# A change to a kernel

A Trainium2 kernel in Tile. Each change is traced through the code before it is run; then its result is given, and at the end why.

## The inputs

From the reference program:

~~~python
D_MODEL = 1024
BATCH = 1
SEQ = 128
DEPTH = 2
DEC_BATCH = 1
DEC_SEQ = 512
PAST_LEN = 128
N_GROUPS = 4
GROUP_W = D_MODEL // N_GROUPS
HEAD_DIM = 64
CONV_CH = GROUP_W
CONV_WIDTH = 3
SGU_W = GROUP_W
SGU_HEADS = SGU_W // HEAD_DIM
CHUNK = 128
MLA_HEADS = 4
MLA_NOPE = 64
MLA_ROPE = 32
MLA_V = GROUP_W // MLA_HEADS
MLA_Q_LORA = D_MODEL // 4
MLA_KV_LORA = D_MODEL // 8
SWA_HEADS = GROUP_W // HEAD_DIM
SWA_KV_HEADS = 2
SWA_GROUP = SWA_HEADS // SWA_KV_HEADS
SWA_WINDOW = 128
SWA_BLOCK = 128
Q_BLOCK = 128
MLP_HIDDEN = 4 * D_MODEL
GRID_W = 64
ROPE_THETA = 10000.0
EPS = 1e-6
N_MOD = 6
IN_COLS = 3 * CONV_CH + 2 * SGU_W + MLA_Q_LORA + MLA_KV_LORA + MLA_ROPE + (SWA_HEADS + 2 * SWA_KV_HEADS) * HEAD_DIM
MLA_SCALE = (MLA_NOPE + MLA_ROPE) ** -0.5
SWA_SCALE = HEAD_DIM ** -0.5
NEG_INF = -1e30
kernel_name = 'hybrid_flow_prefix_step'
~~~

The reference program's inputs, by name, type and shape:

~~~text
x_prompt: float32 [1, 128, 1024]
x_sample: float32 [1, 512, 1024]
cache_mla_ckv: float32 [1, 2, 128, 128]
cache_mla_kpe: float32 [1, 2, 128, 32]
cache_swa_k: float32 [1, 2, 128, 2, 64]
cache_swa_v: float32 [1, 2, 128, 2, 64]
c: float32 [1, 1024]
c_ctx: float32 [1024]
w_ada: float32 [2, 1024, 6144]
b_ada: float32 [2, 6144]
norm1: float32 [2, 1024]
norm2: float32 [2, 1024]
w_in: float32 [2, 1024, 2208]
conv_w: float32 [2, 3, 256]
sgu_norm: float32 [2, 256]
sgu_w: float32 [2, 4, 128, 128]
sgu_b: float32 [2, 4, 128]
mla_q_norm: float32 [2, 256]
mla_w_q_up: float32 [2, 256, 384]
mla_kv_norm: float32 [2, 128]
mla_w_kv_up: float32 [2, 128, 512]
swa_sink: float32 [2, 4]
w_out: float32 [2, 1024, 1024]
mlp_w1: float32 [2, 1024, 4096]
mlp_w2: float32 [2, 4096, 1024]
final_norm: float32 [1024]
~~~

## The kernel

This version passes the check below. Parts that the changes do not touch are left out, as marked.

~~~python
from contextlib import ExitStack
import numpy as np
import concourse.bass as bass
import concourse.tile as tile
from concourse import mybir
from concourse._compat import with_exitstack
from concourse.masks import make_identity
F32 = mybir.dt.float32
F32R = mybir.dt.float32r
BF16 = mybir.dt.bfloat16
AF = mybir.ActivationFunctionType
ALU = mybir.AluOpType
AX = mybir.AxisListType
PSUM = bass.MemoryType.PSUM
D = 1024
KT = 8
LAT = 512
CTX = 128
TOK = LAT + CTX
DEPTH = 2
HID = 4096
EPS = 1e-6
MLA_SCALE = 96 ** -0.5
SWA_SCALE = 0.125
GELU_C = 0.044715
ADA_PLAN = ((4, 4, 4), 1, (0,) * 8, (1,1,1,0,0,0,0,0))
K_FIRST = (0, 1, 2, 3, 6, 7, 4, 5)
NB = 4
POOLED = (0, 1, 2, 3)
C1 = ((1, 1), )
C2 = ((1, 1, 0), (1, 0, 0))
SIDE = ()
ORDER2 = ("sgu", "up", "ckv", "cq", "kpe", "k", "q", "v")
GELU_S = float(np.sqrt(2.0 / np.pi))
HALVES = ((0, 384), (384, 256))
REGIONS = (((0, 384, 0),), ((384, 128, 0), (512, 128, 1)))
U_SQ, U_SK, U_AC, U_AX, U_AB = 0, 2, 3, 5, 7
U_W1 = 9
U_W2 = 41
N_UNITS = 73
V_BADA, V_N1, V_N2, V_QN, V_CW, V_SB, V_END = 0, 48, 56, 64, 66, 72, 76
R_KV, R_SG, R_SINK, R_END = 0, 128, 384, 388
@with_exitstack
def step_kernel(ctx, tc, xT, wf, wt, wt3, wo1, wo2, wq, wkvs, wada, wnat, wnat2, vec, rows, fnorm, cvec, cache, kpec,
                masks, rope_s, rope_q, rope_k, o_y, o_ckv, o_kpe, o_k, o_v):
    nc = tc.nc
    const = ctx.enter_context(tc.tile_pool(name="const", bufs=1))
    lay = ctx.enter_context(tc.tile_pool(name="lay", bufs=1))
    pool_a = ctx.enter_context(tc.tile_pool(name="pa", bufs=12))
    pool_b = ctx.enter_context(tc.tile_pool(name="pb", bufs=6))
    pool_p = ctx.enter_context(tc.tile_pool(name="pp", bufs=5))
    pool_t = ctx.enter_context(tc.tile_pool(name="pt", bufs=3))
    rawp = ctx.enter_context(tc.tile_pool(name="raw", bufs=3))
    hlp = ctx.enter_context(tc.tile_pool(name="hl", bufs=4))
    t2 = ctx.enter_context(tc.tile_pool(name="t2", bufs=3))
    sm = ctx.enter_context(tc.tile_pool(name="sm", bufs=2))
    mm = ctx.enter_context(tc.tile_pool(name="mm", bufs=2, space=PSUM))
    fl = ctx.enter_context(tc.tile_pool(name="fl", bufs=2, space=PSUM))
    s2 = ctx.enter_context(tc.tile_pool(name="s2", bufs=2, space=PSUM))
    uid = [0]
    def nm(s):
        uid[0] += 1
        return f"{s}_{uid[0]}"
    turn = [0]
    def bank(s="bk", which=None):
        if which is None:
            which = turn[0]
            turn[0] ^= 1
        return (mm, fl)[which].tile([128, 512], F32, tag=("mm", "fl")[which], name=nm(s))
    def bank2(s="bk2"):
        return s2.tile([128, 2, 512], F32, tag="s2", name=nm(s))
    def ta(shape, s, dt=F32R):
        return pool_a.tile(shape, dt, tag="a", name=nm(s))
    def tb(shape, s, dt=F32R):
        return pool_b.tile(shape, dt, tag="b", name=nm(s))
    def tp(shape, s):
        return pool_p.tile(shape, F32, tag="p", name=nm(s))
    def tt(shape, s, dt=F32R):
        return pool_t.tile(shape, dt, tag="t", name=nm(s))
    def pair():
        return [ta([128, 2, TOK], "y") for _ in range(2)]
    def tmp2(shape, s):
        return t2.tile(shape, F32, tag="t2", name=nm(s))
    def f(ap):
        return ap.bitcast(F32)
    x = const.tile([128, KT, TOK], F32, name="x")
    cb = const.tile([128, 2, D], F32, name="cb")
    cs = const.tile([128, 2, KT], F32, name="cs")
    nc.sync.dma_start(out=cs, in_=cvec)
    vecs = []
    for l in range(DEPTH):
        vecs.append(const.tile([128, V_END], F32, name=f"vec{l}"))
# ... lines 93 to 95 left out
    ident = const.tile([128, 128], F32, name="ident")
    make_identity(nc, ident)
    ones = const.tile([128, 1], F32, name="ones")
    nc.vector.memset(ones, 1.0)
    mhalf = const.tile([128, 8], F32, name="mhalf")
    nc.gpsimd.memset(mhalf, -0.5)
    fn = const.tile([128, KT], F32, name="fn")
    msk = const.tile([128, 768], BF16, name="msk")
    rq = const.tile([128, TOK], F32, name="rq")
    def late_consts():
        wide = tt([128, 768], "wide", F32)
        nc.sync.dma_start(out=wide, in_=masks)
        nc.vector.tensor_copy(msk, wide)
        nc.sync.dma_start(out=vecs[1], in_=vec[1])
        nc.sync.dma_start(out=rq, in_=rope_q)
        nc.sync.dma_start(out=fn, in_=fnorm)
    ce = const.tile([128, 2, KT], F32, name="ce")
# ... lines 113 to 116 left out
    def broadcast_c():
        for g in range(2):
            for j in range(2):
                ps = bank("cb")
                for i in range(4):
                    k = 4 * j + i
                    nc.tensor.matmul(ps[:, 128 * i:128 * (i + 1)], lhsT=cs[:, g, k:k + 1].to_broadcast([128, 128]),
                                     rhs=ident, start=True, stop=True)
                nc.scalar.copy(cb[:, g, 512 * j:512 * (j + 1)], ps)
    modt = [const.tile([128, 2, 48], F32, name=f"mod{l}") for l in range(DEPTH)]
    mods = [[modt[l][:, g, :] for g in range(2)] for l in range(DEPTH)]
    gains = [[[const.tile([128, KT], F32, name=f"gain{l}{g}{n}") for n in range(2)] for g in range(2)]
             for l in range(DEPTH)]
    def ada_tile(l, ct, pool=None):
        raw = pool([128, D], "adaw", F32) if pool else rawp.tile([128, D], F32, tag="raw", name=nm("adaw"))
        nc.sync.dma_start(out=raw, in_=wada[l, ct])
        junk = bank2("junk").rearrange("p a b -> p (a b)")
        for g in range(2):
            nc.vector.tensor_tensor_reduce(
                out=raw if g else junk, in0=raw, in1=cb[:, g, :], op0=ALU.mult, op1=ALU.add, scale=1.0,
                scalar=vecs[l][:, V_BADA + ct:V_BADA + ct + 1], accum_out=mods[l][g][:, ct:ct + 1])
        v, k = divmod(ct, KT)
        if v in (1, 4):
            gain(l, v // 4, k, 1)
    def gain(l, n, k, w):
        base, c0 = (V_N1, V_N2)[n], (KT, 4 * KT)[n] + k
        for g in range(2):
            nc.vector.scalar_tensor_tensor(
                out=gains[l][g][n][:, k:k + w], in0=mods[l][g][:, c0:c0 + w], scalar=1.0,
                in1=vecs[l][:, base + k:base + k + w], op0=ALU.add, op1=ALU.mult)
    class AdaRows:
        def __init__(self, k0, nk):
            self.k0, self.nk = k0, nk
            self.ps = bank2("adar") if nk == 4 else bank("adar").rearrange("p (v n) -> p v n", v=2)
        def step(self, k, raw):
            w = 128 * self.nk
            for v in range(2):
                nc.tensor.matmul(self.ps[0:2, v, :], lhsT=cs[:, :, k], rhs=raw[:, w * v:w * v + w],
                                 start=(k == 0 and (v == 0 or self.nk == 4)),
                                 stop=(k == KT - 1 and (v == 1 or self.nk == 4)))
        def finish(self):
            k0, nk = self.k0, self.nk
            r = ta([128, 2, 128 * nk], "adas", F32)
            nc.scalar.copy(r[0:2], self.ps[0:2])
            pt = bank("adat")
            for v in range(2):
                for k in range(nk):
                    c0 = 2 * (nk * v + k)
                    nc.tensor.transpose(pt[:, c0:c0 + 2], r[0:2, v, 128 * k:128 * k + 128], ident[0:2, 0:2])
            for v in range(2):
                c0 = KT * v + k0
                nc.vector.tensor_tensor(
                    out=modt[0][:, :, c0:c0 + nk].rearrange("p g k -> p k g"),
                    in0=pt[:, 2 * nk * v:2 * nk * (v + 1)].rearrange("p (k g) -> p k g", g=2),
                    in1=vecs[0][:, V_BADA + c0:V_BADA + c0 + nk].unsqueeze(2).to_broadcast([128, nk, 2]), op=ALU.add)
            gain(0, 0, k0, nk)
    def ada_stream():
        for v in range(2, 6):
            for k in range(KT):
                yield 0, v * KT + k
        for ct in range(48):
            yield 1, ct
    ada_it = ada_stream()
    ada_block = [0]
    def ada_steps(n, pool=None):
        for _ in range(n):
            t = next(ada_it, None)
            if t is not None:
                ada_tile(*t, pool)
    def load_unit(src, n=1024, pool=False):
        raw = rawp.tile([128, 1024], F32, tag="raw", name=nm("raw"))
        nc.sync.dma_start(out=raw[:, :n], in_=src)
        hl = hlp.tile([128, 2, 1024], F32R, tag="hl", name=nm("hl"))
        nc.scalar.copy(hl[:, 0, :n], raw[:, :n])
        (nc.gpsimd if pool else nc.vector).tensor_sub(hl[:, 1, :n], raw[:, :n], f(hl[:, 0, :n]))
        return hl
    def transpose(out, src):
        nc.tensor.transpose(out, src, ident)
    def mm3(out, lhs, rhs, start, stop):
        nc.tensor.matmul(out, lhsT=lhs[0], rhs=rhs[0], start=start, stop=False)
        nc.tensor.matmul(out, lhsT=lhs[0], rhs=rhs[1], start=False, stop=False)
        nc.tensor.matmul(out, lhsT=lhs[1], rhs=rhs[0], start=False, stop=stop)
    def split(h_out, l_out, src):
        nc.scalar.copy(h_out, src)
        nc.vector.tensor_sub(l_out, src, f(h_out))
    class Norm:
        def __init__(self):
            self.rb = None
            self.s = tp([128, TOK], "ss")
        def add(self, k, t0, n, pool=False):
            if k == 0:
                nc.scalar.activation(self.s[:, t0:t0 + n], x[:, k, t0:t0 + n], AF.Square)
                return
            sq = tmp2([128, 384], "sq")
            nc.scalar.activation(sq[:, :n], x[:, k, t0:t0 + n], AF.Square)
            (nc.gpsimd if pool else nc.vector).tensor_add(self.s[:, t0:t0 + n], self.s[:, t0:t0 + n], sq[:, :n])
        def start(self):
            for k in range(KT):
                for t0, n in HALVES:
                    self.add(k, t0, n)
            self.rb = tp([128, TOK], "rbs")
            for half in range(2):
                rb = self.rstd(half)
                t0, n = HALVES[half]
                nc.scalar.copy(self.rb[:, t0:t0 + n], rb[:, :n])
        def rstd(self, half):
# ... lines 223 to 226 left out
            for i in range(nt):
                nc.tensor.matmul(ps[:, i:i + 1], lhsT=self.s[:, t0 + 128 * i:t0 + 128 * (i + 1)],
                                 rhs=ones, start=True, stop=True)
            st = sm.tile([128, 2, 4], F32, tag="nst", name=nm("nst"))
            nc.vector.tensor_scalar(out=st[:, 0, :nt], in0=ps[:, :nt], scalar1=1.0 / D, scalar2=EPS,
                                    op0=ALU.mult, op1=ALU.add)
            nc.gpsimd.tensor_tensor(out=st[:, 1, :nt], in0=st[:, 0, :nt], in1=mhalf[:, :nt], op=ALU.pow)
            for i in range(nt):
                nc.tensor.matmul(rb[:, 128 * i:128 * (i + 1)],
                                 lhsT=st[:, 1, i:i + 1].to_broadcast([128, 128]), rhs=ident,
                                 start=True, stop=True)
            return rb
    def first_modulate():
# ... lines 240 to 244 left out
        for k in range(KT):
            raw = (tb if k % 2 == 0 or k >= 6 else tt)([128, D], "adan", F32)
            nc.sync.dma_start(out=raw, in_=wnat[k])
            ar.step(k, raw)
# ... lines 249 to 276 left out
        def __init__(self, norm, l, which):
            self.norm, self.l, self.which, self.sh = norm, l, which, (0, 24)[which]
            self.h, self.rb = [None] * KT, [None] * 2
# ... lines 280 to 300 left out
        def __init__(self, norm):
            self.norm, self.rb, self.h = norm, [None] * 2, None
        def step(self, half, k):
            t0, n = HALVES[half]
            if k == 0:
                self.rb[half] = self.norm.rstd(half)
            if k % 2 == 0:
                self.y = ta([128, 2, 384], "yo", F32)
            nc.vector.scalar_tensor_tensor(out=self.y[:, k % 2, :n], in0=x[:, k, t0:t0 + n], scalar=fn[:, k:k + 1],
                                           in1=self.rb[half][:, :n], op0=ALU.mult, op1=ALU.mult)
            if k % 2:
                (nc.sync if k % 4 == 1 else nc.scalar).dma_start(out=o_y[:, k - 1:k + 1, t0:t0 + n],
                                                                 in_=self.y[:, :, :n])
    def act(h, k, t0, n):
        return h[k][:, 0, t0:t0 + n], h[k][:, 1, t0:t0 + n]
    def gate_add(ps, m, half, l, gate, norm):
        b0 = HALVES[half][0]
        for t0, n, g in REGIONS[half]:
            nc.vector.scalar_tensor_tensor(
                out=x[:, m, t0:t0 + n], in0=ps[:, t0 - b0:t0 - b0 + n],
                scalar=mods[l][g][:, gate + m:gate + m + 1], in1=x[:, m, t0:t0 + n],
                op0=ALU.mult, op1=ALU.add)
        if norm is not None:
            norm.add(m, *HALVES[half], m < 6)
    def layer(l, h, next_norm, nxt):
        vl = vecs[l]
        row = lay.tile([128, R_END], F32, tag="row", name=nm("row"))
        nc.sync.dma_start(out=row, in_=rows[l].partition_broadcast(128))
        nsink = lay.tile([128, 4], F32, tag="nsink", name=nm("nsink"))
        nc.vector.tensor_scalar_mul(nsink, row[:, R_SINK:R_SINK + 4], -1.0)
        sink = row[:, R_SINK:R_SINK + 4]
        def tm_block(srcs, kn, cols, evac):
            seq = (0, 1, 3, 2) if l == 0 else (0, 1, 2, 3)
            us = {i: load_unit(srcs[i], kn * cols) for i in seq}
            ks = [i * kn + k for i in seq for k in range(kn)]
            if l == 0:
                ada_steps(ADA_PLAN[0][ada_block[0]], tt)
                ada_block[0] += 1
            for tiles in ((0, 1, 2), (3, 4)):
                if len(tiles) == 3:
                    pss = {t: bank("tm") for t in tiles}
                else:
                    two = bank2("tm")
                    pss = {t: two[:, i, :] for i, t in enumerate(tiles)}
                for i in seq:
                    u = us[i]
                    for t in tiles:
                        for k in range(kn):
                            kk = i * kn + k
                            mm3(pss[t][:, :cols], act(h, kk, 128 * t, 128),
                                (u[:, 0, k * cols:(k + 1) * cols], u[:, 1, k * cols:(k + 1) * cols]),
                                kk == ks[0], kk == ks[-1])
                for t in tiles:
                    evac(t, pss[t])
        st = lay.tile([128, 3, 8], F32, tag="st", name=nm("st"))
        rstd = lay.tile([128, 3, 8], F32, tag="rstd", name=nm("rstd"))
        def tm_rstd(kind, tiles, width, pre=1.0):
            a, b = tiles[0], tiles[-1] + 1
            nc.vector.tensor_scalar(out=st[:, kind, a:b], in0=st[:, kind, a:b], scalar1=pre / width,
                                    scalar2=EPS, op0=ALU.mult, op1=ALU.add)
            nc.gpsimd.tensor_tensor(out=rstd[:, kind, a:b], in0=st[:, kind, a:b], in1=mhalf[:, a:b], op=ALU.pow)
        def sumsq(kind, t, src):
            junk = tmp2([128, 256], "junk")
            nc.scalar.activation(junk[:, :src.shape[-1]], src, AF.Square, accum_out=st[:, kind, t:t + 1])
        cq = tb([128, 5, 256], "cq", F32)
        ckp = tb([128, 1280], "ckp", F32)
        ckv = ckp[:, 0:640].rearrange("p (t d) -> p t d", t=5)
        kp = ckp[:, 640:1280].rearrange("p (t d) -> p t d", t=5)
        def evac_q(t, ps):
            nc.scalar.copy(cq[:, t, :], ps[:, :256])
            sumsq(0, t, ps[:, :256])
            nc.scalar.copy(kp[:, t, 0:32], ps[:, 256:288])
            if t in (2, 4):
                tiles = (0, 1, 2) if t == 2 else (3, 4)
                tm_rstd(0, tiles, 256)
                for i in tiles:
                    nc.vector.tensor_scalar_mul(cq[:, i, :], cq[:, i, :], rstd[:, 0, i:i + 1])
            if t == 4:
                nc.sync.dma_start(out=o_kpe[l], in_=kp[:, 4, 0:32])
# ... lines 380 to 395 left out
        def gelu2(out, ps):
            a = tmp2([128, 256], "ga")
            nc.scalar.activation(a, ps, AF.Square)
            nc.vector.scalar_tensor_tensor(out=a, in0=a, scalar=1.0 / GELU_C, in1=ps, op0=ALU.add, op1=ALU.mult)
            nc.scalar.activation(a, a, AF.Tanh, scale=GELU_S * GELU_C)
            nc.vector.scalar_tensor_tensor(out=out, in0=a, scalar=1.0, in1=ps, op0=ALU.add, op1=ALU.mult)
        def evac_u(t, ps):
            nc.scalar.copy(ckv[:, t, :], ps[:, 256:384])
            sumsq(1, t, ps[:, 256:384])
            gelu2(u_t[:, t, :], ps[:, :256])
            if t in (2, 4):
                tiles = (0, 1, 2) if t == 2 else (3, 4)
                tm_rstd(1, tiles, 128)
                for i in tiles:
                    nc.vector.scalar_tensor_tensor(
                        out=ckv[:, i, :], in0=ckv[:, i, :], scalar=rstd[:, 1, i:i + 1],
                        in1=row[:, R_KV:R_KV + 128], op0=ALU.mult, op1=ALU.mult)
            if t == 4:
                nc.sync.dma_start(out=o_ckv[l], in_=ckv[:, 4, :])
        kw = tb([128, 2, TOK], "kw")
        vw = tb([128, 5, 2, 2, 64], "vw")
        vctx = lay.tile([128, 128], F32, tag="vctx", name=nm("vctx"))
# ... lines 418 to 439 left out
        tm_block([wt3[l, i] for i in range(4)], 2, 288, evac_q)
        ws = load_unit(wkvs[l, :, 512:1024], 512)
        wsH, wsL = (ws[:, s, 0:512].rearrange("p (h q) -> p h q", h=4) for s in range(2))
        for hd in range(4):
            ps = bank("sgu")
            d0 = 64 * hd
            mm3(ps[:, :320], (wsH[:, hd, :], wsL[:, hd, :]),
                (vhl[0][:, :, d0:d0 + 64], vhl[1][:, :, d0:d0 + 64]), True, True)
            nc.vector.scalar_tensor_tensor(
                out=u_t[:, :, d0:d0 + 64], in0=ps[:, :320].rearrange("p (t d) -> p t d", t=5),
                scalar=vl[:, V_SB + hd:V_SB + hd + 1], in1=u_t[:, :, d0:d0 + 64],
                op0=ALU.add, op1=ALU.mult)
        fillers = [wf[l, U_SK], wf[l, U_SQ], wf[l, U_SQ + 1]]
        fillers += [wf[l, un + c] for c in range(2) for un in (U_AC, U_AX, U_AB)] + [wo1[l, m] for m in range(8)]
        loaded = []
        def next_unit():
            while fillers and len(loaded) < 2:
                src = fillers.pop(0)
                loaded.append(load_unit(src, src.shape[-1]))
            return loaded.pop(0)
        def fm_tile():
            u = next_unit()
            out = []
            for t0, n in HALVES:
                ps = bank("fm", 1)
                for k in range(KT):
                    mm3(ps[:, :n], (u[:, 0, 128 * k:128 * (k + 1)], u[:, 1, 128 * k:128 * (k + 1)]),
                        act(h, k, t0, n), k == 0, k == KT - 1)
                out.append(ps)
                if t0 == 0:
                    yield
            if l == 0:
                ada_steps(ADA_PLAN[1])
            return out
        def run(gen):
            for _ in gen:
                pass
        rs = tt([128, 2, LAT], "rs", F32)
        nc.sync.dma_start(out=rs, in_=rope_s)
        cc = tp([128, 2, 128], "cc")
        nc.sync.dma_start(out=cc, in_=cache[l, :, 1:3, :])
        qw = [tb([128, 2, TOK], "qw") for _ in range(2)]
        xc = lay.tile([128, 3, 128], F32, tag="xc", name=nm("xc"))
        split(kw[:, 0, 256:384], kw[:, 1, 256:384], cc[:, 0, :])
        split(vw[:, 2, :, 0, :], vw[:, 2, :, 1, :], cc[:, 1, :].rearrange("p (n d) -> p n d", n=2))
        def qk(i):
            pss = yield from fm_tile()
            raw, tmp = tp([128, LAT], "fr"), tp([128, LAT], "ft")
            sc = -SWA_SCALE if i < 2 else 1.0
            nc.scalar.activation(raw[:, 0:384], pss[0][:, 0:384], AF.Copy, scale=sc)
            nc.scalar.activation(raw[:, 384:LAT], pss[1][:, 0:128], AF.Copy, scale=sc)
            nc.scalar.activation(xc[:, i, :], pss[1][:, 128:256], AF.Copy, scale=sc)
            if i == 2:
                nc.sync.dma_start(out=o_k[l], in_=xc[:, 2, :])
            nc.vector.stream_shuffle(out=tmp, in_=raw, mask=[z ^ 16 for z in range(32)])
            nc.gpsimd.tensor_mul(raw, raw, rs[:, 0, :])
            nc.vector.tensor_mul(tmp, tmp, rs[:, 1, :])
            nc.vector.tensor_add(raw, raw, tmp)
            if i < 2:
                split(qw[i][:, 0, 0:LAT], qw[i][:, 1, 0:LAT], raw)
            else:
                for o, z in ((0, 0), (384, 256)):
                    split(kw[:, 0, o:o + 256], kw[:, 1, o:o + 256], raw[:, z:z + 256])
        y_sgu = pair()
        def sgu_fm():
            for c in range(2):
                for t0, n in HALVES:
                    ps = bank("sgut", 1)
                    for i in range(n // 128):
                        transpose(ps[:, 128 * i:128 * (i + 1)], u_t[:, t0 // 128 + i, 128 * c:128 * (c + 1)])
                    yield
                    nc.scalar.activation(y_sgu[c][:, 0, t0:t0 + n], ps[:, :n], AF.Copy, scale=0.5)
                    nc.vector.scalar_tensor_tensor(
                        out=y_sgu[c][:, 1, t0:t0 + n], in0=ps[:, :n], scalar=0.5,
                        in1=f(y_sgu[c][:, 0, t0:t0 + n]), op0=ALU.mult, op1=ALU.subtract)
        y_conv = pair()
        cbuf = [None] * 4
        def conv_c(c):
            pc = yield from fm_tile()
            t, y = tt([128, TOK], "ct", F32), tp([128, TOK], "cy")
            cbuf[2 * c], cbuf[2 * c + 1] = t, y
            for (t0, n), ps in zip(HALVES, pc):
                nc.scalar.copy(t[:, t0:t0 + n], ps[:, :n])
        def conv_x(c):
            t, y = cbuf[2 * c], cbuf[2 * c + 1]
            px = yield from fm_tile()
            for (t0, n), ps in zip(HALVES, px):
                nc.vector.tensor_mul(t[:, t0:t0 + n], t[:, t0:t0 + n], ps[:, :n])
            w = vl[:, V_CW + 3 * c:V_CW + 3 * c + 3]
            nc.scalar.activation(y, t, AF.Copy, scale=w[:, 1:2])
            for a, b in ((0, LAT), (LAT, TOK)):
                nc.vector.scalar_tensor_tensor(out=y[:, a + 1:b], in0=t[:, a:b - 1], scalar=w[:, 0:1],
                                               in1=y[:, a + 1:b], op0=ALU.mult, op1=ALU.add)
                nc.vector.scalar_tensor_tensor(out=y[:, a:b - 1], in0=t[:, a + 1:b], scalar=w[:, 2:3],
                                               in1=y[:, a:b - 1], op0=ALU.mult, op1=ALU.add)
        def conv_b(c):
            y = cbuf[2 * c + 1]
            pb = yield from fm_tile()
            for (t0, n), ps in zip(HALVES, pb):
                nc.vector.tensor_mul(y[:, t0:t0 + n], y[:, t0:t0 + n], ps[:, :n])
            split(y_conv[c][:, 0, :], y_conv[c][:, 1, :], y)
        y_swa = pair()
        RNG = ((0, 3), (0, 4), (1, 4), (2, 3))
        MSK = (384, 128, 128, 0)
        ORDER = ((0, 1, 2, 3), (2, 3, 4, 1))
        def finish(pv, dst, kt, r0, q0, n):
            yt = tmp2([128, 256], "yt")
            r = slice(r0, r0 + 64)
            nc.scalar.copy(yt[0:64, :n], pv[64:128, :n])
            nc.vector.tensor_add(yt[r, :n], pv[0:64, :n], yt[0:64, :n])
            split(dst[kt][r, 0, q0:q0 + n], dst[kt][r, 1, q0:q0 + n], yt[r, :n])
        PS, PTS = {}, {}
        def swa_front(i):
            hq, hf = divmod(i, 2)
            n, g = divmod(hq, 2)
            r = slice(64 * n, 64 * n + 64)
            S = bank2("S")
            P = PS[i] = [tp([128, 512], "P") for _ in range(2)]
            a = sm.tile([128, 4, 2], F32, tag="as", name=nm("as"))
            for j in range(2):
                c = 2 * hf + j
                k0, kn = RNG[c]
                w = 128 * kn
                mm3(S[:, j, :w], (qw[g][r, 0, 128 * c:128 * c + 128], qw[g][r, 1, 128 * c:128 * c + 128]),
                    (kw[r, 0, 128 * k0:128 * k0 + w], kw[r, 1, 128 * k0:128 * k0 + w]), True, True)
            for j in range(2):
                c = 2 * hf + j
                w = 128 * RNG[c][1]
                nc.vector.tensor_tensor_reduce(
                    out=P[j][:, :w], in0=S[:, j, :w], in1=msk[:, MSK[c]:MSK[c] + w], op0=ALU.add, op1=ALU.min,
                    scale=1.0, scalar=nsink[:, hq:hq + 1], accum_out=a[:, 0, j:j + 1])
                nc.scalar.activation(P[j][:, :w], P[j][:, :w], AF.Exp, scale=-1.0, bias=a[:, 0, j:j + 1],
                                     accum_out=a[:, 1, j:j + 1])
                nc.scalar.activation(a[:, 2, j:j + 1], a[:, 0, j:j + 1], AF.Exp, bias=sink[:, hq:hq + 1])
                nc.vector.tensor_add(a[:, 1, j:j + 1], a[:, 1, j:j + 1], a[:, 2, j:j + 1])
                nc.vector.reciprocal(a[:, 3, j:j + 1], a[:, 1, j:j + 1])
                nc.gpsimd.tensor_scalar(out=P[j][:, :w], in0=P[j][:, :w], scalar1=a[:, 3, j:j + 1], scalar2=1.0,
                                        op0=ALU.mult, op1=ALU.mult)
            yield
        def swa_back(i):
            hq, hf = divmod(i, 2)
            n, g = divmod(hq, 2)
            P = PS.pop(i)
            PT = [tt([128, 2, 2, 256], "PT") for _ in range(2)]
            kts = ORDER[hf]
            for b in range(2):
                ps = bank("pt", 0)
                for i in range(2):
                    kt = kts[2 * b + i]
                    js = [j for j in range(2) if 0 <= kt - RNG[2 * hf + j][0] < RNG[2 * hf + j][1]]
                    for jj, j in enumerate(js):
                        lk = kt - RNG[2 * hf + j][0]
                        transpose(ps[:, 256 * i + 128 * jj:256 * i + 128 * jj + 128],
                                  P[j][:, 128 * lk:128 * lk + 128])
                w = 512 if b == 0 else 384
                split(PT[b][:, 0].rearrange("p a b -> p (a b)")[:, :w],
                      PT[b][:, 1].rearrange("p a b -> p (a b)")[:, :w], ps[:, :w])
            yield
            pv = bank("pv", 0)
            seq = [(0, 0), (1, 0), (0, 1), (1, 1), (0, 3), (1, 3), (1, 2), (0, 2)]
            for z, (s, i) in enumerate(seq):
                kt = kts[i]
                q0, qn = (0, 256) if i < 3 else ((128, 128) if hf == 0 else (0, 128))
                lhs = vw[:, kt, n, :, :].rearrange("p s d -> p (s d)") if s == 0 else vw[:, kt, n, 0, :]
                nc.tensor.matmul(pv[0:128 if s == 0 else 64, q0:q0 + qn], lhsT=lhs, rhs=PT[i // 2][:, s, i % 2, :qn],
                                 start=(z == 0), stop=(z == len(seq) - 1))
            finish(pv, y_swa, n, 64 * g, 256 * hf, 256)
        def ctx_softmax(S, P, snk):
            a = sm.tile([128, 4, 4], F32, tag="ac", name=nm("ac"))
# ... lines 609 to 619 left out
            else:
                nc.vector.tensor_reduce(out=a[:, 0, :], in_=S, op=ALU.max, axis=AX.X, negate=True)
                for i in range(4):
                    nc.scalar.activation(P[:, i, :], S[:, i, :], AF.Exp, bias=a[:, 0, i:i + 1],
# ... lines 624 to 626 left out
        def ctx_transpose(P):
            ps = bank("ptc", 0)
            for i in range(4):
                transpose(ps[:, 128 * i:128 * i + 128], P[:, i, :])
            nc.scalar.copy(P.rearrange("p a b -> p (a b)"), ps)
        def swa_ctx_front():
            S2 = bank2("sc")
            S = [S2[:, i // 2, 128 * (i % 2):128 * (i % 2) + 128] for i in range(4)]
            for hq in range(4):
                n, g = divmod(hq, 2)
                r = slice(64 * n, 64 * n + 64)
                nc.tensor.matmul(S[hq], lhsT=xc[r, g, :], rhs=xc[r, 2, :], start=True, stop=True)
            P = PS["ctx"] = tt([128, 4, 128], "pc", F32)
            ctx_softmax(S, P, True)
            yield
        def swa_ctx_back():
            P = PS.pop("ctx")
            ctx_transpose(P)
            yield
            pv = bank("pvc", 0).rearrange("p (n q) -> p n q", n=4)
            for hq in range(4):
                n, g = divmod(hq, 2)
                nc.tensor.matmul(pv[64 * g:64 * g + 64, n, :], lhsT=vctx[:, 64 * n:64 * n + 64],
                                 rhs=P[:, hq, :], start=True, stop=True)
            for n in range(2):
                split(y_swa[n][:, 0, LAT:], y_swa[n][:, 1, LAT:], pv[:, n, :])
        def out_tile(m, half, parts, nrm):
            t0, n = HALVES[half]
            ps = bank("out", 1)
            for i, (k, u, c0) in enumerate(parts):
                mm3(ps[:, :n], (u[:, 0, c0:c0 + 128], u[:, 1, c0:c0 + 128]), act(ys, k, t0, n),
                    i == 0, i == len(parts) - 1)
            gate_add(ps, m, half, l, 16, nrm)
        def parts1(u):
            return [(k, u, 128 * k) for k in range(6)]
        def out1(m):
            parts = parts1(next_unit())
            out_tile(m, 0, parts, None)
            if m < NB:
                yield
                out_tile(m, 1, parts, None)
            if l == 0:
                ada_steps(ADA_PLAN[3][m])
        up = {}
        cqT = [ta([128, 2, TOK], "cqT") for _ in range(2)]
        def mla_cq():
            for c in range(2):
                for t0, n in HALVES:
                    ps = bank("cqt", 0)
                    for i in range(n // 128):
                        transpose(ps[:, 128 * i:128 * (i + 1)], cq[:, t0 // 128 + i, 128 * c:128 * (c + 1)])
                    g = vl[:, V_QN + c:V_QN + c + 1]
                    nc.scalar.activation(cqT[c][:, 0, t0:t0 + n], ps[:, :n], AF.Copy, scale=g)
                    nc.vector.scalar_tensor_tensor(
                        out=cqT[c][:, 1, t0:t0 + n], in0=ps[:, :n], scalar=g, in1=f(cqT[c][:, 0, t0:t0 + n]),
                        op0=ALU.mult, op1=ALU.subtract)
                    yield
        ckvT = ta([128, 2, TOK], "ckvT")
        ckx = lay.tile([128, 2, 128], F32R, tag="ckx", name=nm("ckx"))
        kx = lay.tile([128, 4, 128], F32, tag="kx", name=nm("kx"))
        qx = lay.tile([128, 4, 128], F32, tag="qx", name=nm("qx"))
        vm = [ta([128, 5, 2, 2, 64], "vm") for _ in range(2)]
        vmx = lay.tile([128, 256], F32, tag="vmx", name=nm("vmx"))
        kk = [tb([128, 2, TOK], "kk") for _ in range(2)]
        NOPE = (slice(0, 64), slice(64, 128))
        ROPE = (slice(64, 128), slice(0, 64))
        def mla_ckv():
            ckc = tmp2([128, 128], "ckc")
            nc.sync.dma_start(out=ckc, in_=cache[l, :, 0, :])
            ps = bank("ckt", 0)
            for i in range(4):
                transpose(ps[:, 128 * i:128 * i + 128], ckv[:, i, :])
            split(ckvT[:, 0, 0:LAT], ckvT[:, 1, 0:LAT], ps)
            split(ckvT[:, 0, LAT:TOK], ckvT[:, 1, LAT:TOK], ckc)
            yield
            ps = bank("ckt", 0)
            transpose(ps[:, 0:128], ckv[:, 4, :])
            split(ckx[:, 0, :], ckx[:, 1, :], ps[:, 0:128])
            yield
        def mla_kpe():
            kpc = tmp2([128, 128], "kpc")
            nc.sync.dma_start(out=kpc, in_=kpec[l])
            ps = bank("kpt", 0)
            for i in range(4):
                transpose(ps[:, 128 * i:128 * i + 128], kp[:, i, :])
            for i in range(2):
                r = ROPE[i]
                split(kk[i][r, 0, 0:LAT], kk[i][r, 1, 0:LAT], ps[r, :])
                split(kk[i][r, 0, LAT:], kk[i][r, 1, LAT:], kpc[r, :])
            yield
            ps = bank("kpt", 0)
            transpose(ps[:, 0:128], kp[:, 4, :])
            for i in range(2):
                for hd in (i, i + 2):
                    nc.scalar.copy(kx[ROPE[i], hd, :], ps[ROPE[i], 0:128])
            yield
        def mla_v():
            for t in range(6):
                ps = bank("vup", 0)
                mm3(ps[:, :256], (ckvT[:, 0, 128 * t:128 * t + 128], ckvT[:, 1, 128 * t:128 * t + 128]) if t < 5
                    else (ckx[:, 0, :], ckx[:, 1, :]),
                    (up["kv"][:, 0, 256:512], up["kv"][:, 1, 256:512]), True, True)
                if t < 5:
                    for i in range(2):
                        split(vm[i][:, t, :, 0, :], vm[i][:, t, :, 1, :],
                              ps[:, 128 * i:128 * i + 128].rearrange("p (h d) -> p h d", h=2))
                else:
                    nc.scalar.copy(vmx, ps[:, :256])
                yield
        def mla_k(pair):
            w = tuple(up["kv"][:, s, 128 * pair:128 * pair + 128] for s in range(2))
            for t0, n in HALVES:
                ps = bank("kup", 0)
                mm3(ps[:, :n], w, (ckvT[:, 0, t0:t0 + n], ckvT[:, 1, t0:t0 + n]), True, True)
                for i in range(2):
                    r = NOPE[i]
                    split(kk[i][r, 0, t0:t0 + n], kk[i][r, 1, t0:t0 + n], ps[r, :n])
                yield
            ps = bank("kx", 0)
            mm3(ps[:, 0:128], w, (ckx[:, 0, :], ckx[:, 1, :]), True, True)
            for i in range(2):
                nc.scalar.copy(kx[NOPE[i], 2 * pair + i, :], ps[NOPE[i], 0:128])
            yield
        def mla_q(pair, qq):
            for t0, n in HALVES:
                e = min(t0 + n, LAT) - t0
                pq = [bank("qup", 0) for _ in range(2)]
                for z in (1, 0):
                    for k in range(2):
                        c0 = 512 * k + 256 * pair + 128 * z
                        mm3(pq[z][:, :n], (up["q"][:, 0, c0:c0 + 128], up["q"][:, 1, c0:c0 + 128]),
                            (cqT[k][:, 0, t0:t0 + n], cqT[k][:, 1, t0:t0 + n]), k == 0, k == 1)
                rot = tmp2([128, 384], "rot")
# ... lines 760 to 773 left out
        def mla_front(i):
            hd, hf = divmod(i, 2)
            ke, qq = kk[hd % 2], qqs[hd]
            P = PS[i] = [tp([128, TOK], "Pm") for _ in range(2)]
            a = sm.tile([128, 4, 2], F32, tag="as", name=nm("as"))
            for j in range(2):
                c = 2 * hf + j
                S = bank2("S")
                for z in range(2):
                    mm3(S[:, z, :320], (qq[:, 0, 128 * c:128 * c + 128], qq[:, 1, 128 * c:128 * c + 128]),
                        (ke[:, 0, 320 * z:320 * z + 320], ke[:, 1, 320 * z:320 * z + 320]), True, True)
                nc.vector.tensor_reduce(out=a[:, 0, j:j + 1], in_=S[:, :, :320], op=ALU.max, axis=AX.XY, negate=True)
                nc.scalar.activation(P[j].rearrange("p (a b) -> p a b", a=2), S[:, :, :320], AF.Exp,
                                     bias=a[:, 0, j:j + 1], accum_out=a[:, 1, j:j + 1])
# ... lines 788 to 791 left out
        def mla_back(i):
            hd, hf = divmod(i, 2)
            P = PS.pop(i)
            PT = [tt([128, 2, 2, 256], "PTm") for _ in range(3)]
# ... lines 796 to 807 left out
            pv = bank("pv", 0)
            seq = [(s, kt) for kt in range(4) for s in range(2)] + [(1, 4), (0, 4)]
            for z, (s, kt) in enumerate(seq):
                v = vm[hd // 2][:, kt, hd % 2]
                lhs = v.rearrange("p s d -> p (s d)") if s == 0 else v[:, 0, :]
                nc.tensor.matmul(pv[0:128 if s == 0 else 64, 0:256], lhsT=lhs, rhs=PT[kt // 2][:, s, kt % 2, :],
                                 start=(z == 0), stop=(z == len(seq) - 1))
            finish(pv, y_mla, hd // 2, 64 * (hd % 2), 256 * hf, 256)
        def mla_ctx_front():
            S = bank2("sc")[:, 0, :].rearrange("p (h k) -> p h k", h=4)
            for hd in range(4):
                nc.tensor.matmul(S[:, hd, :], lhsT=qx[:, hd, :], rhs=kx[:, hd, :], start=True, stop=True)
            P = PS["ctx"] = tp([128, 4, 128], "pc")
            ctx_softmax(S, P, False)
            yield
        def mla_ctx_back():
            P = PS.pop("ctx")
            ctx_transpose(P)
            yield
            pv = bank("pvc", 0).rearrange("p (n q) -> p n q", n=4)
            for hd in range(4):
                r0 = 64 * (hd % 2)
                nc.tensor.matmul(pv[r0:r0 + 64, hd // 2, :], lhsT=vmx[:, 64 * hd:64 * hd + 64],
                                 rhs=P[:, hd, :], start=True, stop=True)
            for n in range(2):
                split(y_mla[n][:, 0, LAT:], y_mla[n][:, 1, LAT:], pv[:, n, :])
        qqs = [None] * 4
        def q_pair(pair):
            for i in range(2):
                qqs[2 * pair + i] = (tb if pair == 0 else ta)([128, 2, LAT], "qq")
            yield from mla_q(pair, qqs[2 * pair:2 * pair + 2])
        y_mla = []
        def side():
            yield from qk(1)
            yield
            for c in range(2):
                yield from conv_c(c)
                yield
                yield from conv_x(c)
                yield
                yield from conv_b(c)
                yield
            for piece in SIDE:
                if piece in later:
                    run(later.pop(piece)())
                    yield
        def pairs(fronts, backs, fill, counts):
            run(fronts[0])
            for i, back in enumerate(backs):
                if i + 1 < len(fronts):
                    run(fronts[i + 1])
                n = counts[i % len(counts)]
                for z in range(len(n)):
                    for _ in range(n[z]):
                        next(fill, None)
                    next(back, None)
                run(back)
        def load_up():
            up["kv"] = load_unit(wkvs[l, :, 0:512], 512)
            up["q"] = load_unit(wq[l])
            yield
        later = dict(sgu=sgu_fm, up=load_up, ckv=mla_ckv, cq=mla_cq, kpe=mla_kpe, k=lambda: mla_k(0),
                     q=lambda: q_pair(0), v=mla_v)
        run(qk(2))
        run(qk(0))
        s_ = side()
        pairs([swa_front(i) for i in range(7)] + [swa_ctx_front(), swa_front(7)],
              [swa_back(i) for i in range(7)] + [swa_ctx_back(), swa_back(7)], s_, C1)
        run(s_)
        for piece in ORDER2:
            if piece in later:
                run(later.pop(piece)())
        y_mla.extend(tb([128, 2, TOK], "ymla") for _ in range(2))
        ys = y_conv + y_sgu + y_swa + y_mla
        def side2():
            for m in range(8):
                yield from out1(m)
                yield
        def second():
            run(mla_k(1))
            run(q_pair(1))
            yield from mla_front(4)
        s_ = side2()
        pairs([mla_front(i) for i in range(4)] + [second(), mla_front(5), mla_ctx_front(), mla_front(6), mla_front(7)],
              [mla_back(i) for i in range(6)] + [mla_ctx_back(), mla_back(6), mla_back(7)], s_, C2)
        run(s_)
        norm2 = Norm()
        mod = Modulate(norm2, l, 1)
        uo = [load_unit(wo2[l, i]) for i in range(2)]
        def parts2(m):
            return [(6 + k, uo[m // 4], 512 * k + 128 * (m % 4)) for k in range(2)]
        def out2(m, half, parts):
            out_tile(m, half, parts, norm2)
        for m in range(8):
            out2(m, 0, parts2(m))
        for m in range(NB):
            out2(m, 1, parts2(m))
        done = 0
        for m in range(NB, 8):
            out2(m, 1, parts1(load_unit(wo1[l, m], 768)) + parts2(m))
            while m > NB and done * (7 - NB) < 6 * (m - NB):
                mod.step(0, done)
                done += 1
        mod.step(0, 6)
        mod.step(0, 7)
        h2 = mod.h
        def mlp1_tile(u, ui, half):
            t0, n = HALVES[half]
            ps = bank("w1")
            for k in range(KT):
                mm3(ps[:, :n], (u[:, 0, 128 * k:128 * (k + 1)], u[:, 1, 128 * k:128 * (k + 1)]),
                    act(h2, k, t0, n), k == 0, k == KT - 1)
            r, q = tp([128, 384], "rr")[:, :n], tp([128, 384], "rq")[:, :n]
            hh = ui[:, 0, t0:t0 + n]
            nc.scalar.activation(r, ps[:, :n], AF.Relu)
            nc.gpsimd.tensor_mul(q, r, r)
            nc.scalar.activation(hh, r, AF.Square)
            nc.vector.tensor_sub(ui[:, 1, t0:t0 + n], q, f(hh))
        def mlp1(j):
            ut = [(ta if j % 2 == 0 else tb)([128, 2, TOK], "u") for _ in range(4)]
            if j == 0:
                us = [load_unit(wf[l, U_W1 + i], pool=i in POOLED) for i in range(4)]
                for half in range(2):
                    for i in range(4):
                        mlp1_tile(us[i], ut[i], half)
                        if half == 0 and i == 0:
                            for k in range(KT):
                                mod.step(1, k)
            else:
                for i in range(4):
                    u = load_unit(wf[l, U_W1 + 4 * j + i])
                    for half in range(2):
                        mlp1_tile(u, ut[i], half)
                    if l == 0:
                        ada_steps(2 if j == 1 else 1)
            return ut
        def mlp2_tile(ut, u, m, half, nrm):
            t0, n = HALVES[half]
            ps = bank("w2")
            for k in range(4):
                c0 = 256 * k + 128 * (m % 2)
                mm3(ps[:, :n], (u[:, 0, c0:c0 + 128], u[:, 1, c0:c0 + 128]), act(ut, k, t0, n), k == 0, k == 3)
            gate_add(ps, m, half, l, 40, nrm)
        def mlp2(j, ut):
            if j < 7:
                for i in range(4):
                    u = load_unit(wf[l, U_W2 + 4 * j + i])
                    for m in (2 * i, 2 * i + 1):
                        for half in range(2):
                            mlp2_tile(ut, u, m, half, None)
                    if l == 0:
                        ada_steps(1)
            else:
                us = [load_unit(wf[l, U_W2 + 4 * j + i]) for i in range(4)]
                for m in range(8):
                    mlp2_tile(ut, us[m // 2], m, 0, next_norm)
                for m in range(8):
                    mlp2_tile(ut, us[m // 2], m, 1, next_norm)
                    if m >= 2:
                        nxt.step(0, m - 2)
# ... lines 968 to 981 left out
def _rope(dim):
    rows = LAT // 64
    row = np.repeat(np.arange(rows, dtype=np.float32), 64)
    col = np.tile(np.arange(64, dtype=np.float32), rows)
# ... lines 986 to 994 left out
def _fm(v):
    return np.swapaxes(v.reshape(v.shape[:-1] + (-1, 128)), -1, -2)
def _units(w, kts, cols):
    return w.reshape(kts, 128, cols).transpose(1, 0, 2).reshape(128, kts * cols)
def _pack(inp):
    c = np.ascontiguousarray
# ... lines 1001 to 1003 left out
    w_in = inp["w_in"]
    ab, ac, ax, u, v, cq, ckv, kpe, sq, sk, sv = np.split(
        w_in, np.cumsum([256, 256, 256, 256, 256, 256, 128, 32, 256, 128]), axis=-1)
    wf = np.empty((DEPTH, N_UNITS, 128, 1024), np.float32)
    wt = np.empty((DEPTH, 2, 4, 128, 768), np.float32)
    wt3 = np.empty((DEPTH, 4, 128, 576), np.float32)
# ... lines 1010 to 1013 left out
    for l in range(DEPTH):
        s4 = sq[l].reshape(D, 2, 2, 64)
        for g in range(2):
            wf[l, U_SQ + g] = _units(s4[:, :, g, :].reshape(D, 128), KT, 128)
        wf[l, U_SK] = _units(sk[l], KT, 128)
        for i in range(2):
            s = slice(128 * i, 128 * i + 128)
            wf[l, U_AC + i] = _units(ac[l][:, s], KT, 128)
            wf[l, U_AX + i] = _units(ax[l][:, s], KT, 128)
            wf[l, U_AB + i] = _units(ab[l][:, s], KT, 128)
        w = inp["w_out"][l]
        w = np.concatenate([w[0:512], w[768:1024], w[512:768]])
# ... lines 1026 to 1029 left out
        for m in range(32):
            wf[l, U_W1 + m] = _units(inp["mlp_w1"][l][:, 128 * m:128 * m + 128], KT, 128)
        for j in range(8):
            for i in range(4):
                wf[l, U_W2 + 4 * j + i] = _units(
                    inp["mlp_w2"][l][512 * j:512 * j + 512, 256 * i:256 * i + 256], 4, 256)
        b0 = np.concatenate([u[l], ckv[l]], axis=-1)
        b1 = np.concatenate([v[l], sv[l]], axis=-1)
        b2 = np.concatenate([cq[l], kpe[l]], axis=-1)
        for i in range(4):
            s = slice(256 * i, 256 * i + 256)
# ... lines 1041 to 1051 left out
        wkvs[l, :, 512:] = inp["sgu_w"][l].transpose(2, 0, 1).reshape(128, 512)
    a["wo1"], a["wo2"], a["wf"], a["wt"], a["wt3"], a["wq"], a["wkvs"] = wo1, wo2, wf, wt, wt3, wq, wkvs
    wa = inp["w_ada"][0].reshape(KT, 128, 6, D)
    a["wnat"] = c(wa[:, :, 0:2, 0:512].reshape(KT, 128, D))
# ... lines 1056 to 1068 left out
    a["kpec"] = c(np.tile(inp["cache_mla_kpe"][0].transpose(0, 2, 1), (1, 4, 1)))
# ... lines 1070 to 1086 left out
_ORDER = ["xT", "wf", "wt", "wt3", "wo1", "wo2", "wq", "wkvs", "wada", "wnat", "wnat2", "vec", "rows", "fnorm", "cvec", "cache", "kpec",
          "masks", "rope_s", "rope_q", "rope_k"]
_OUTS = [(128, KT, TOK), (DEPTH, 128, 128), (DEPTH, 128, 32), (DEPTH, 128, 128), (DEPTH, 128, 128)]
def kernel(**inputs):
# ... lines 1091 to 1095 left out
    for name in _ORDER:
        arr = packed[name]
        arrays[f"in_{name}"] = arr
        args.append(nc.dram_tensor(f"in_{name}", arr.shape, mybir.dt.from_np(arr.dtype), kind="ExternalInput").ap())
    for i, shape in enumerate(_OUTS):
        args.append(nc.dram_tensor(f"out_{i}", shape, F32, kind="ExternalOutput").ap())
    with tile.TileContext(nc) as tc:
        step_kernel(tc, *args)
    res = _run(nc, [arrays], core_ids=[0]).results[0]
    y, ckv, kpe, k, v = (res[f"out_{i}"] for i in range(5))
    yt = y.transpose(2, 1, 0).reshape(TOK, D)
    return (np.ascontiguousarray(yt[LAT:])[None], np.ascontiguousarray(yt[:LAT])[None], ckv[None], kpe[None],
            np.ascontiguousarray(k.transpose(0, 2, 1)).reshape(DEPTH, 128, 2, 64)[None],
            v.reshape(DEPTH, 128, 2, 64)[None])
~~~

## The check

Each version is built for the chip and then run in the instruction-level simulator with its race detector on. The run must end, and the outputs must be finite and agree with the reference within bounds. A version can fail by a data race, a semaphore race, a deadlock, NaN or inf, wrong values, a read of memory that it has not written, or a refusal by the build. The simulator fills memory that was never written with NaN and refuses most reads of bytes that still belong to an earlier tile. Tile gives a tile its slot at its first write; tiles of one tag take their slots in the order in which the code first writes them, while other ready work may be reordered; a deadlock over slots is found when the kernel is built. The race detector takes semaphore waits and drains, with what follows from them, as order. Queue order serves between TensorE's matmuls and transposes, except in the row-tile case below; on another engine it does not order a compute instruction's write after an earlier compute instruction's read, whatever the distance. It also counts as data races, when nothing orders them, two engines on one PSUM bank and 32-partition quadrant, reads included; two matmuls from different row tiles of one tiling mode into one bank and quadrant; and two Pool instructions in which different Q7 cores both read or both write the same 16 partitions, the cores being counted from each operand's start partition. A wait on an engine's compute instruction covers its earlier compute instructions. Most reads of SBUF or PSUM bytes last written under another tensor's name are refused, padding included.

## Change 1, to the kernel above

~~~diff
--- before.py
+++ after.py
@@ -23,7 +23,7 @@
 MLA_SCALE = 96 ** -0.5
 SWA_SCALE = 0.125
 GELU_C = 0.044715
-ADA_PLAN = ((4, 4, 4), 1, (0,) * 8, (1,1,1,0,0,0,0,0))
+ADA_PLAN = ((4, 4, 4), 1, (0,) * 8, (1,0,0,0,0,0,0,0))
 K_FIRST = (0, 1, 2, 3, 6, 7, 4, 5)
 NB = 4
 POOLED = (0, 1, 2, 3)
@@ -331,7 +331,7 @@
         sink = row[:, R_SINK:R_SINK + 4]
         def tm_block(srcs, kn, cols, evac):
             seq = (0, 1, 3, 2) if l == 0 else (0, 1, 2, 3)
-            us = {i: load_unit(srcs[i], kn * cols) for i in seq}
+            us = {i: load_unit(srcs[i], kn * cols, l == 0) for i in seq}
             ks = [i * kn + k for i in seq for k in range(kn)]
             if l == 0:
                 ada_steps(ADA_PLAN[0][ada_block[0]], tt)
~~~

### Trace

1. The hunks.
 - Hunk 1: the fourth entry of `ADA_PLAN` goes from `(1,1,1,0,...)` to `(1,0,0,...)`. It is read in `out1` as `ada_steps(ADA_PLAN[3][m])`, so it sets how many `ada_tile` calls fall there. These touch `raw` slots of tag "raw", an `s2` bank pair, columns of `modt`, and columns of `gains`.
 - Hunk 2: in `tm_block`, `load_unit` receives `l == 0` as `pool`. In layer 0 the residual `tensor_sub` into `hl[:, 1, :n]` moves from VectorE to GpSimd. Tags "raw" and "hl", shapes and indices are unchanged.

2. Does the GpSimd subtraction use legal operands? The line is `(nc.gpsimd if pool else nc.vector).tensor_sub(hl[:, 1, :n], raw[:, :n], f(hl[:, 0, :n]))`. `raw` comes from `rawp` and `hl` from `hlp`, both SBUF pools. The Trainium skill's PSUM page bars GpSimd from PSUM only, and no operand lies there.

3. Are its producers ordered? `raw` is written by the `nc.sync.dma_start` and `hl[:, 0]` by `nc.scalar.copy`, both on other engines. Tile derives semaphores from these tracked accesses. All three operands start at partition 0, so each Q7 core reads and writes its own 16 partitions. The TensorE readers of `u[:, 1, ...]` depend on the GpSimd write, and the next holder of an `hl` slot waits for the release. Slot counts and first-write order are unchanged: the DMA first writes `raw`, ScalarE first writes `hl`. This hunk closes.

4. How many tiles does the stream hold, and in what order? `ada_stream` yields layer 0 for `v in range(2, 6)`, 8 columns each: numbers 0-7 are v=2 (ct 16-23), 8-15 are v=3 (ct 24-31), 16-23 are v=4 (ct 32-39), 24-31 are v=5 (ct 40-47). Then come 48 of layer 1, 80 in all.

5. Does the stream still run dry by the end of layer 0? The calls are 12 from the `tm_block` plan `(4, 4, 4)`; 9 from `fm_tile` (`fillers` opens with 3 q/k units and 6 conv units); `out1`, 3 before and 1 after; `mlp1` with j=1..7, 8 + 24 = 32; `mlp2` with j<7, 28. The total is 84 before and 82 after, both at least 80. The total closes; the deadlines need their own test.

6. Is the gate for `out1` ready? `gate_add(ps, m, half, l, 16, nrm)` reads columns 16-23, numbers 0-7. The 12 calls in `tm_block` cover them.

7. Is the second modulation ready? `mod = Modulate(norm2, l, 1)` has `self.sh` equal to 24 and serves the second norm, whose scale is `gains[l][g][1]`. These columns are written one at a time: in `ada_tile`, `if v in (1, 4): gain(l, v // 4, k, 1)`. With v=4 it writes `gains[0][g][1][:, k:k+1]` from number 16+k.

8. How far has the stream advanced when `mod.step` runs? Before: 12 + 9 + 3 = 24, so numbers 0-23, exactly all of v=3 and v=4. After: in `out1`, m=0 adds 1, m=1 adds 0, m=7 adds 0, so 12 + 9 + 1 = 22. The last taken is number 21, ct 37, k=5. Numbers 22 and 23, ct 38 and 39, remain.

9. Does anything take them before use? After `run(s_)` come `out2`, the `mod.step(0, done)` calls, then `mod.step(0, 6)` and `mod.step(0, 7)`. `out2` reaches `out_tile`, `gate_add` and `norm2.add`; none calls `ada_steps`. `mlp1(0)` takes the `j == 0` branch, which has none either. The next `ada_steps` is at j=1 or in `mlp2(0)`, after both steps. `ADA_PLAN[2]` is all zeros.

10. Who writes gain columns 6 and 7 before then? `AdaRows.finish` calls `gain(0, 0, k0, nk)`, which writes n=0 only. Each gain tile is its own named tile in `const`, with no memset printed. So `gains[0][0][1]` and `gains[0][1][1]` at columns 6 and 7 are unwritten when step k=6 needs them. The body of `Modulate.step` is left out; the printed constructor, the names and the exact count of 24 fix what it needs. Tile keeps program order between this read and the later write, so no reordering brings the write forward.

11. Does the v=5 gate of `mlp2` also miss? It reads columns 40-47, numbers 24-31. The calls between `mlp1` and `mlp2` are partly left out, so no finding is taken here.

12. Weighing: the GpSimd hunk holds. The shortened plan leaves two scale columns of layer 0's second norm unproduced when modulation tiles 6 and 7 consume them, on every schedule. The memory there was never written and holds the simulator's NaN fill; that read is expected to come first, and NaN in `h2` would be its consequence. The forecast is a failure on a read of unwritten memory.

Verdict before the run: it reads memory that it has not written, or goes out of bounds (chance of passing: 4 in 100).

### Result

The version read memory that it had not written, or went out of bounds.

~~~text
RuntimeError: Attempt to read data for sbuf tensor gain001_125 (id: 21) accessed memory that's uninitialized
~~~

## Trying a fix

Steps 8 to 10 found this fault: `gain001` in the message is layer 0, group 0, second norm (l=0, g=0, n=1); the suffix 125 and id 21 add nothing. Stream numbers 22 and 23 must be taken after `out1` and before `mod.step(0, 6)`.

~~~diff
--- before.py
+++ after.py
@@ -903,4 +903,6 @@
         for m in range(NB):
             out2(m, 1, parts2(m))
+            if l == 0 and m < 2:
+                ada_steps(1)
         done = 0
         for m in range(NB, 8):
~~~

Two calls after `out1` bring the count to 12 + 9 + 1 + 2 = 24 before any `mod.step`, so columns 6 and 7 exist for both groups, and the total returns to 84. Later deadlines, likely the v=5 gate too, stand as before the change. The new risk is the slot order of "raw" and "s2"; each added tile is released by its own VectorE work, so a deadlock looks unlikely. Both hunks stay. Chance of passing: 92 in 100.

The patched version passed the check.

The pass confirms that two draws before the modulation steps cure the fault; the patched version was not run on a chip. The short `out1` plan and the GpSimd hunk stay, and the two draws taken from `out1` are made in the `out2` loop instead. "must be taken after `out1`" is false: draws inside `out1`, or a larger entry in `(4, 4, 4)`, come before `mod.step(0, 6)` too.

## Why change 1 failed

The deciding rule, that bytes must be written before they are read, comes from the message; the counts come from the code. Before the change, 3 calls in `out1` made exactly 24, with none to spare. The body of `step` is left out, so the reading instruction is inferred.

On a chip (not run), the code's order would use stale SBUF bytes as scales, so values would likely be wrong.

The trace in hindsight. The forecast was right, by the right cause. Step 8 decided it, and step 10 named the tiles; both hold, except that numbers 0-23 in step 8 are all of v=2 as well as v=3 and v=4. Steps 8 to 10 rest partly on left-out lines, among them two of the three `tm_block` calls and, as step 10 said, the body of `step`. The totals of step 5 recount to 84 and 82 against 80, and the patched version asks for 84 again, of which the stream yields 80. Step 11 stays open for the changed version, which stopped earlier; the patched version passed with the earlier count of 24 before `mlp1`. Step 3's closing of the GpSimd hunk agrees with that pass, since the patched version keeps `load_unit(srcs[i], kn * cols, l == 0)`.

To carry over. When a change thins or delays the calls that draw from an ordered generator of values, count the calls made before each first use of its values, column by column; a sufficient total by the end does not show that each deadline is met.
